# A change to a kernel

A Trainium2 kernel in raw Bass. Each change is traced through the code before it is run; then its result is given, and at the end why.

## The inputs

From the reference program:

~~~python
D_MODEL = 2048
BATCH = 1
SEQ = 512
DEPTH = 1
HEAD_DIM = 64
N_Q_HEADS = 16
N_KV_HEADS = 2
GROUP = N_Q_HEADS // N_KV_HEADS
WINDOW = 128
BLOCK = 128
ROT_DIM = HEAD_DIM // 4
ROPE_THETA = 500000.0
Q_W = N_Q_HEADS * HEAD_DIM
KV_W = N_KV_HEADS * HEAD_DIM
SSM_W = D_MODEL // 2
SSM_GC = 16
SSM_G = SSM_W // SSM_GC
SSM_P = 64
D_FF = 4 * D_MODEL
MIX_W = Q_W + SSM_W
IN_W = Q_W + 2 * KV_W + SSM_W + 2 * D_MODEL
EPS = 1e-6
kernel_name = "hybrid_swa_sink_s5_gated_block"
_drawn_inputs = setup_inputs
def setup_inputs(seed: int = 0) -> dict:
    key = jax.random.key(seed)
    ks = jax.random.split(key, 24)
    f32 = jnp.float32
    nrm = lambda k, shp, s: jax.random.normal(k, shp, f32) * s
    x = jax.random.normal(ks[0], (BATCH, SEQ, D_MODEL), f32)
    gain = lambda k: 1.0 + nrm(k, (DEPTH, D_MODEL), 0.02)
    n_idx = jnp.arange(SSM_P, dtype=f32)
    lam_re = -0.5 + nrm(ks[9], (DEPTH, SSM_G, SSM_P), 0.01)
    lam_im = jnp.pi * n_idx[None, None, :] + nrm(ks[10], (DEPTH, SSM_G, SSM_P), 0.01)
    log_dt = jax.random.uniform(ks[11], (DEPTH, SSM_G), f32, math.log(1e-3), math.log(1e-1))
    return {
        "x": x,
        "norm_mix_pre": gain(ks[1]),
        "norm_mix_post": gain(ks[2]),
        "norm_mlp_pre": gain(ks[3]),
        "norm_mlp_post": gain(ks[4]),
        "w_in": nrm(ks[5], (DEPTH, D_MODEL, IN_W), D_MODEL ** -0.5),
        "sinks": nrm(ks[6], (DEPTH, N_Q_HEADS), 0.5),
        "lam_re": lam_re,
        "lam_im": lam_im,
        "log_dt": log_dt,
        "b_re": nrm(ks[12], (DEPTH, SSM_G, SSM_P, SSM_GC), (2 * SSM_GC) ** -0.5),
        "b_im": nrm(ks[13], (DEPTH, SSM_G, SSM_P, SSM_GC), (2 * SSM_GC) ** -0.5),
        "c_re": nrm(ks[14], (DEPTH, SSM_G, SSM_GC, SSM_P), (2 * SSM_P) ** -0.5),
        "c_im": nrm(ks[15], (DEPTH, SSM_G, SSM_GC, SSM_P), (2 * SSM_P) ** -0.5),
        "d_skip": nrm(ks[16], (DEPTH, SSM_G, SSM_GC), 1.0),
        "w_glu": nrm(ks[17], (DEPTH, SSM_W, 2 * SSM_W), SSM_W ** -0.5),
        "w_branch": nrm(ks[18], (DEPTH, MIX_W, D_MODEL), (MIX_W // 2) ** -0.5),
        "w_out": nrm(ks[19], (DEPTH, D_MODEL, D_MODEL), D_MODEL ** -0.5),
        "w_up": nrm(ks[20], (DEPTH, D_MODEL, D_FF), D_MODEL ** -0.5),
        "w_down": nrm(ks[21], (DEPTH, D_FF, D_MODEL), D_FF ** -0.5),
    }
def setup_inputs(seed=0):
    import zlib
    import numpy as np
    out = dict(_drawn_inputs(seed))
    spreads = {}
    factors = {'norm_mix_pre': 2.876,
     'norm_mix_post': 3.72,
     'norm_mlp_pre': 14.307,
     'norm_mlp_post': 52.522,
     'sinks': 6.081,
     'lam_re': 200.0,
     'lam_im': 38.0,
     'log_dt': 39.944,
     'b_re': 52.896,
     'b_im': 52.96,
     'c_re': 52.76,
     'c_im': 53.168}
    for name, (base, spread) in spreads.items():
        noise = np.random.default_rng([zlib.crc32(name.encode()), seed]).standard_normal(out[name].shape)
        drawn = base * np.exp(spread * noise) if base else spread * noise
        out[name] = __import__('jax').numpy.asarray(drawn.astype(out[name].dtype))
    for name, factor in factors.items():
        out[name] = (out[name] * factor).astype(out[name].dtype)
    return out
~~~

## The kernel

This version passes the check below. Parts that the changes do not touch are left out, as marked.

~~~python
from contextlib import ExitStack
import numpy as np
import concourse.bass as bass
from concourse import mybir
F32 = mybir.dt.float32
F32R = mybir.dt.float32r
I32 = mybir.dt.int32
ALU = mybir.AluOpType
ACT = mybir.ActivationFunctionType
AX = mybir.AxisListType.X
P = 128
T = 512
D = 2048
FF = 4 * D
HEAD = 64
N_Q, N_KV = 16, 2
SSM_W, SSM_G, SSM_C, SSM_S = 1024, 64, 16, 64
ROT, THETA = 16, 500000.0
EPS = 1e-6
KT = D // P
CT = SSM_W // P
ST = SSM_G * SSM_S // P
NW = SSM_S * CT
RING = 4
EJ = 8
QC = T // 2
LC = QC // 2
N_SSM0, SSM_PER = 37, 7
NPOW = 9
TT_N = T // P
U_Q, U_U, U_GATE = 0, 20, 36
U_GLU, U_BR, U_OUT, U_UP = 100, 116, 148, 180
N_GROUP = FF // 512
# ... lines 34 to 40 stand in the diff
WIN = 192
LOG2E = 1.4426950408889634
LN2_HI, LN2_LO = 0.693359375, -2.12194440e-4
MAGIC = 12582912.0
EXP_COEF = [1 / 5040., 1 / 720., 1 / 120., 1 / 24., 1 / 6., 0.5, 1.0]
TWO_PI = (6.28125, 0.00193500518798828125, 3.0199159819e-7)
PI_SAFE = 3.1415925
class Count:
    def __init__(self, sem):
        self.sem, self.n, self.turn, self.per = sem, 0, None, 0
    def value(self):
        return self.n if self.turn is None else self.turn * self.per + self.n
    def enter(self, turn, first, per):
        self.turn, self.per, self.at = turn, per, self.n
        self.n -= first * per
    def leave(self, first, end):
        done = self.n + first * self.per - self.at
        assert done == self.per, f"{self.sem}: {done} a turn, {self.per} given"
        self.n = self.at + (end - first) * self.per
        self.turn, self.per = None, 0
# ... lines 61 to 66 stand in the diff
    base = (nc.sbuf_base + 31) // 32 * 32
    def at(name, shape, kib, dt=F32):
        return nc.alloc_sbuf_tensor_at(name, [P] + shape, dt, offset=base + int(kib * 1024))
    RAW = at("w_raw", [RING, 4, 256], 0)
    WH = at("w_hi", [RING, 4, 256], 16, F32R)
    WL = at("w_lo", [RING, 4, 256], 32, F32R)
    HH = at("h_hi", [KT, T], 48, F32R)
    HL = at("h_lo", [KT, T], 80, F32R)
    YH = at("y_hi", [CT, T], 144, F32R)
    YL = at("y_lo", [CT, T], 160, F32R)
    OSH = at("o_ssm_hi", [CT, T], 80, F32R)
    OSL = at("o_ssm_lo", [CT, T], 96, F32R)
    ML = at("m_lo", [KT, T], 144, F32R)
    XT = at("x", [KT, T], 112)
    U = at("u", [CT, T], 112)
    Q = at("q", [8, T], 128)
    MH = at("m_hi", [KT, T], 112, F32R)
    NPB = 12
    PB = at("probs", [NPB, 2, 256], 144)
    PTB = at("probs_t", [2, 2, 4, P], 168)
    ROPE = at("rope", [2, T], 168)
    KV = at("kv_raw", [2, T], 172)
# ... lines 89 to 107 left out
    CST = [at(f"c_stage{k}", [2, 4, 2, 32], kib) for k, kib in enumerate((188.75, 202.5))]
    E = [at(f"rotation{k}", [4, 2, LC], kib) for k, kib in enumerate((191, 170.125))]
    PT = [at("rotation_tmp0", [2 * T // 2], 202.5), at("rotation_tmp1", [T], 164.125)]
    UHL = at("u_hi_lo", [2, T], 174.125, F32R)
    V = at("states", [2, 4, 2, QC + 2], 144)
    M0 = at("prod_cos", [2, QC], 160.125)
    M1 = at("prod_sin", [2, QC], 162.125)
    GS = at("gate_stage", [2, T], 178.125)
    BW = [at(f"b_weights{k}", [2, 2, 2, P], kib) for k, kib in enumerate((195, 166.125))]
    OAH = at("o_attn_hi", [CT, T], 48, F32R)
    OAL = at("o_attn_lo", [CT, T], 64, F32R)
    SG = at("glu_gate", [T], 176)
    OT = at("glu_out", [T], 178)
    GA = at("gate_attn", [2, T], 180)
    GB = at("gate_ssm", [2, T], 184)
    TA = at("branch_attn", [2, T], 188)
    TB = at("branch_sum", [2, T], 192)
    Z = at("mixed", [TT_N, D], 80)
    HL2 = at("h2_lo", [2, KT, 2 * P], 80, F32R)
    HH2 = at("h2_hi", [2, KT, 2 * P], 48, F32R)
    HH2F = at("x1_squares_unused", [D], 152)
    JUNK = at("squares_unused", [TT_N, T], 72)
# ... lines 130 to 135 stand in the diff
    WHD = [at(f"wd_hi{k}", [4, T], kib, F32R) for k, kib in enumerate((16, 24, 64))]
    WLD = [at(f"wd_lo{k}", [4, T], kib, F32R) for k, kib in enumerate((32, 40, 191))]
    ACC = at("mlp_acc", [2, 7, 2, T], 48)
    AF = [at(f"a_first_group{k}", [4, 2, 256], kib) for k, kib in enumerate((112, 120, 128, 136, 168, 104))]
    AS = [at(f"a_second_group{k}", [3, 2, 256], kib) for k, kib in enumerate((144, 150, 156, 162, 176, 182))]
    PLAIN = [at(f"wd_plain{k}", [4, T], kib) for k, kib in enumerate((128, 136, 168, 104))]
    X1F = [at(f"x1_back{t}", [D], kib) for t, kib in enumerate((144, 152, 160, 176))]
    G3 = at("gain_row_last", [D], 0)
    JUNK2 = at("final_squares_unused", [2, T], 8)
    DG = at("rstd_diagonal", [TT_N, P], 192)
    RSTD = at("rstd", [T], 199)
    IDENT = at("ident", [P], 201)
    ONES = at("ones", [P], 202)
    RSTD2 = at("rstd_mlp", [T], 202.5)
    G1C = at("gain_row", [T], 204.5)
    SSQ = at("row_square_sums", [TT_N, 4], 206.5)
    ROW = at("row_scalars", [8, TT_N], 206.5625)
    PW = at("powers", [NPOW, 2, ST], 204.5)
    MAG = at("decay_squared", [ST], 206.75)
    GAIN = at("gain", [4, KT], 206.875)
    COLS = at("cols", [32], 207.125)
# ... lines 157 to 164 left out
    with ExitStack() as ctx:
        main = ctx.enter_context(nc.psum_tensor("main", [P, 4, T], F32))
        side = ctx.enter_context(nc.psum_tensor("side", [P, 4, T], F32))
        def sem(name):
            return ctx.enter_context(nc.semaphore(name))
        raw_landed = [sem(f"raw_landed{s}") for s in range(RING)]
        hi_ready, lo_ready, unit_done = sem("hi_ready"), sem("lo_ready"), sem("unit_done")
# ... lines 172 to 194 left out
            sem("c_done"), sem("y_read"), sem("y_ready"))
        c_landed, bs_landed, gate_ready, gate_stored = (
            [sem("c_landed0"), sem("c_landed1")], sem("bs_landed"), sem("gate_ready"), sem("gate_stored"))
        rot_ready, pool_step, start_ready = sem("rot_ready"), sem("pool_step"), sem("start_ready")
        coef_ready, coef_turned, rows_ready, coef_stored, coef_landed = (
            sem("coef_ready"), sem("coef_turned"), sem("rows_ready"), sem("coef_stored"), sem("coef_landed"))
        ca_ready, bst_ready, cb_done, cbt_ready = (
            sem("ca_ready"), sem("bst_ready"), sem("cb_done"), sem("cbt_ready"))
        yh_ready, yl_ready, oah_ready, oal_ready = (
            sem("yh_ready"), sem("yl_ready"), sem("oah_ready"), sem("oal_ready"))
        sig_ready, osh_ready, osl_ready = sem("sig_ready"), sem("osh_ready"), sem("osl_ready")
        ga_landed, gb_landed, br_ready, mh_ready, ml_ready = (
            sem("ga_landed"), sem("gb_landed"), sem("br_ready"), sem("mh_ready"), sem("ml_ready"))
        sq_ready, row_done, row_std, x1_ready, x1_stored = (
            sem("sq_ready"), sem("row_done"), sem("row_std"), sem("x1_ready"), [sem(f"x1_stored{t}") for t in range(TT_N)])
        xr_landed, g1_landed, g3_landed = (
            [sem(f"xr_landed{t}") for t in range(TT_N)], sem("g1_landed"), sem("g3_landed"))
        turned, h2h_ready, h2l_ready, row_mixed = (
            sem("turned"), sem("h2h_ready"), sem("h2l_ready"), sem("row_mixed"))
        x1sq_ready, diag_ready, spread_done, rstd2_ready = (
            sem("x1sq_ready"), sem("diag_ready"), sem("spread_done"), sem("rstd2_ready"))
# ... lines 216 to 224 stand in the diff
        x1_back, out_ready, out_stored = sem("x1_back"), sem("out_ready"), sem("out_stored")
        dve_step = sem("dve_step")
        def x1_count(t, k):
            whole = t + 1 if t % 2 == 0 else t + k // 4 + 1
            return whole + 3 * (t // 2)
        def out_banks(i):
            return main if i % 2 else side
        S11, S12, S21, S22, S4, S5, S7 = range(7)
        FIRST = ((0, 3, S21), (1, 2, S5), (2, 1, S22), (3, 0, S12))
        SECOND = ((0, 2, S4), (1, 1, S7), (2, 0, S11))
        def is_first(s):
            return PASSES[s // PER][2]
        def column_of(s):
            return PASSES[s // PER][1]
        def pair_of(s):
            return PASSES[s // PER][0] * PER + s % PER
        def products_of(s):
            return FIRST if is_first(s) else SECOND
        def opens(s):
            p = s // PER
            return p == 0 or PASSES[p - 1][1:] != PASSES[p][1:]
        def closes(s):
            p = s // PER
            return s % PER == PER - 1 and (p + 1 == len(PASSES) or PASSES[p + 1][1:] != PASSES[p][1:])
        first_at, n_done, n_closed = [], [], 0
        for s in range(N_SET):
            first_at.append(n_closed)
            n_done.append(2 * sum(not closes(x) for x in range(s)))
            n_closed += len(products_of(s)) if closes(s) else 0
        N_PROD, N_DONE = n_closed, 2 * sum(not closes(x) for x in range(N_SET))
        def first_product(s):
            return first_at[s]
        def is_fresh(s):
            return PASSES.index(next(p for p in PASSES if p[1:] == PASSES[s // PER][1:])) in (s // PER, s // PER - 1) and s < 5 * PER
# ... lines 259 to 265 stand in the diff
        raw_sets = [s for s in range(N_SET) if is_first(s) or not is_early(s)]
        def third_of(s):
            return seconds.index(s)
        def raw_of(s):
            return raw_sets.index(s)
        def used(s, half):
            if s >= N_SET:
                return wd_done, N_DONE + 2 * (s - N_SET) + half + 1
            if closes(s):
                return prod_done, first_product(s) + (2 if half == 0 else len(products_of(s)))
            return wd_done, n_done[s] + half + 1
        def weights_of(s):
            return slice(0, 3) if is_first(s) else slice(1, 4)
        def set_buffer(s):
            return (s % 2, s % 2, s % 2, s % 2, 2, 0)[max(0, s - N_SET + 2)] if s >= N_SET else s % 2
        def pair_sums(s):
            raw = RAWD[raw_of(s) % 3]
            return TS[s % 2], raw, raw[:, slice(1, 3) if is_first(s) else slice(0, 2)]
        def set_part(s, half):
            if s >= N_SET:
                return PLAIN[s - N_SET][:, 2 * half:2 * half + 2]
            if half == (1 if is_first(s) else 0):
                return TS[s % 2][:]
            return RAWD[raw_of(s) % 3][:, 1:3] if is_first(s) else T3[third_of(s) % 2][:].unsqueeze(1)
        def part_ops(s, half):
            return slice(2 * half, 2 * half + (1 if half and s < N_SET and not is_first(s) else 2))
# ... lines 292 to 316 left out
        def _(sp):
            for h, landed in enumerate((first_raw, raw_landed[0])):
                sp.dma_start(RAW[:, 0, 2 * h:2 * h + 2],
                             wstream[0].rearrange("p (k m) -> p k m", k=4)[:, 2 * h:2 * h + 2]).then_inc(landed, 16)
            for k in (2, 3):
                sp.dma_start(XT[:, k], xT[k]).then_inc(x_first[k], 16)
            for n in range(1, RING):
                if n >= 2:
                    sp.wait_ge(*x_pair(n))
                sp.dma_start(RAW[:, n], wstream[n].rearrange("p (k m) -> p k m", k=4)).then_inc(raw_landed[n], 16)
            with sp.Fori(1, N_UNIT // RING) as i:
                for s in range(RING):
                    sp.wait_ge(lo_ready, (i - 1) * RING + s + 1)
                    sp.dma_start(RAW[:, s], wstream[i * RING + s].rearrange("p (k m) -> p k m", k=4)
                                 ).then_inc(raw_landed[s], 16)
            for n, s in enumerate(raw_sets):
                if n == 0:
                    sp.wait_ge(lo_ready, N_UNIT - 4)
                elif n < 3:
                    sp.wait_ge(lo_ready, N_UNIT - 3 + n)
                else:
                    x = raw_sets[n - 3]
                    if not is_early(x):
                        sp.wait_ge(wd_sum, summed.index(x) + 1)
                    if is_first(x):
                        sp.wait_ge(wd_lo, 2 * x + 1)
                    else:
                        sp.wait_ge(wd_third, thirds.index(x) + 1)
                if n == PER:
                    sp.wait_ge(a_stored, 16 * N_PAIR)
                    sp.wait_ge(unit_done, N_UNIT)
                    for kk in (4, 5):
                        sp.dma_start(AF[kk][:], a_dram[kk][:, 0:4]).then_inc(ax_landed[kk], 16)
                if n == PER + 3:
                    for kk in (4, 5):
                        sp.dma_start(AS[kk][:], a_dram[kk][:, 4:7]).then_inc(ay_landed[kk], 16)
                r, w = slice(1 if is_early(s) else 0, 3), weights_of(s)
                sp.dma_start(RAWD[n % 3][:, r], wdown[column_of(s), pair_of(s)][:, w.start + r.start:w.stop]
# ... lines 355 to 361 stand in the diff
                sp.dma_start(X1F[t][:], x1_dram[t]).then_inc(x1_back, 16)
            n = 0
            for t, parts in enumerate((1, 1, 1, 2)):
                for cb in range(2):
                    x = (first_rows, scaled_rows)[cb](t)
                    for c in range(parts):
                        n += 1
                        sp.wait_ge(out_ready, n)
                        r = slice(c * (2 // parts), (c + 1) * (2 // parts))
                        sp.dma_start(out[t][:, cb * 1024 + r.start * T:cb * 1024 + r.stop * T].rearrange("p (n c) -> p n c", c=T),
                                     x[:, r]).then_inc(out_stored, 16)
            sp.wait_ge(out_stored, 16 * n)
        @block.gpsimd
        def _(pool):
            nc.gpsimd.memset(ONES[:], 1.0).then_inc(ones_set, 1)
            for k in range(3):
                pool.dma_start(tmp[k][:], params[k]).then_inc(par_landed, 16)
            for r in range(2, KT // 2):
                if r < 5:
                    pool.wait_ge(x_first[r - 1], 16)
                else:
# ... lines 383 to 396 left out
            for q in range(4):
                for g in range(2):
                    r = 32 * q + 16 * g
                    pool.dma_start(CW[r:r + 16].rearrange("p k (c s) -> p k c s", c=CT),
                                   coef_dram[:, :, q, g].unsqueeze(0).to_broadcast([16, 4, CT, SSM_S])
# ... lines 402 to 407 left out
            ptt = nc.gpsimd.tensor_tensor
            def rotation(c):
# ... lines 410 to 414 left out
                while n < LC:
                    k = n.bit_length()
                    pr, pi = (PW[:, k, x, tiles].unsqueeze(2).unsqueeze(3).to_broadcast([P, 4, 2, n]) for x in range(2))
                    by_sin = PT[min(c, 1)][:, 0:8 * n].rearrange("p (q r j) -> p q r j", q=4, r=2)
                    ptt(rot[:, :, :, n:2 * n], rot[:, :, :, 0:n], pr, ALU.mult)
                    plink(ptt(by_sin, rot[:, :, :, 0:n], pi, ALU.mult))
                    ptt(rot[:, :, 0, n:2 * n], rot[:, :, 0, n:2 * n], by_sin[:, :, 1], ALU.subtract)
                    ins = ptt(rot[:, :, 1, n:2 * n], rot[:, :, 1, n:2 * n], by_sin[:, :, 0], ALU.add)
# ... lines 423 to 437 left out
            def coef(k, c, width):
                x = AST[:, k, 4 * c:4 * c + 4]
                if width == 1:
                    return x.unsqueeze(2).to_broadcast([P, 4, 32])
                return x.unsqueeze(2).unsqueeze(3).to_broadcast([P, 4, 2, 32])
            def c_by_a(c):
# ... lines 444 to 446 left out
                ptt(ca, raw, coef(2, c, 2), ALU.mult)
                plink(ptt(t, raw, coef(3, c, 2), ALU.mult))
                ptt(ca[:, :, 0], ca[:, :, 0], t[:, :, 1], ALU.subtract)
                ptt(ca[:, :, 1], ca[:, :, 1], t[:, :, 0], ALU.add).then_inc(ca_ready, 1)
                pool.wait_ge(ca_ready, c + 1)
            def b_by_state(c):
# ... lines 453 to 456 left out
                ptt(BS[:, :, 0], BSR[:, :, 0], coef(0, c, 1), ALU.mult)
                ptt(BS[:, :, 1], BSR[:, :, 1], coef(4, c, 1), ALU.mult)
                plink(ptt(t, BSR[:], coef(1, c, 2), ALU.mult))
                ptt(BS[:, :, 0], BS[:, :, 0], t[:, :, 1], ALU.subtract)
                ptt(BS[:, :, 1], BS[:, :, 1], t[:, :, 0], ALU.subtract).then_inc(bst_ready, 1)
# ... lines 462 to 487 left out
            def load_gain(b):
                pool.dma_start(G1C[:], gain_rows[0:1, b * T:b * T + T].to_broadcast([P, T])).then_inc(g1_landed, 16)
            def load_x(t):
                pool.dma_start(XR[t][:], x_rows[t]).then_inc(xr_landed[t], 16)
            load_gain(0)
            for t in range(3):
                load_x(t)
            for b in range(1, 4):
                pool.wait_ge(bank_read, B_OUT + b)
                load_gain(b)
            pool.wait_ge(unit_done, U_OUT + 28)
            load_x(3)
            def block_sums(k):
                pool.wait_ge(a_ready, k + 1)
                ptt(OPS[:, 4:6], OPS[:, 1:3], OPS[:, 0:1].to_broadcast([P, 2, 256]), ALU.subtract)
                ptt(OPS[:, 6], OPS[:, 1], OPS[:, 3], ALU.subtract)
                ptt(OPS[:, 7:9], OPS[:, 0:3:2], OPS[:, 3:4].to_broadcast([P, 2, 256]), ALU.subtract).then_inc(sums_ready, 1)
            def store_blocks(k, n):
                pool.wait_ge(ops_lo, k + 1)
                pool.dma_start(a_dram[k][:, 0:n], STG[:, 0:n].bitcast(F32)).then_inc(a_stored, 16)
            def third_sum(s):
                n = third_of(s)
                raw = RAWD[raw_of(s) % 3]
                pool.wait_ge(wd_landed[raw_of(s) % 3], 16 * (raw_of(s) // 3 + 1))
# ... lines 512 to 517 stand in the diff
                x = ACC[:, 0, i]
# ... lines 519 to 529 stand in the diff
        @block.scalar
        def _(act):
            def hi(n, s, turns):
                act.wait_ge(raw_landed[s], turns * 16 + 16)
                if not isinstance(n, int) or n >= RING:
                    act.wait_ge(unit_done, n - (RING - 1))
                nc.scalar.activation(WH[:, s], RAW[:, s], ACT.Copy).then_inc(hi_ready, 1)
            def unit(n0, j, i=0, per=0):
                hi(i * per + (n0 + j), (n0 + j) % RING, i * (per // RING) + (n0 + j) // RING)
            act.dma_start(GAIN[:], gains.rearrange("p (a k) -> p a k", a=4)).then_inc(small_landed, 16)
            for k in range(2):
                act.dma_start(XT[:, k], xT[k]).then_inc(x_first[k], 16)
            def h_hi(ks):
                for k in ks:
                    if k < 4:
                        act.wait_ge(x_first[k], 16)
                    elif k % 2 == 0:
                        act.wait_ge(*x_pair(k // 2))
                    nc.scalar.activation(HH[:, k], XT[:, k], ACT.Copy, scale=GAIN[:, 0, k:k + 1]).then_inc(xh_ready, 1)
            def x_square(n):
                if n >= 2:
                    act.wait_ge(xsum_step, 1)
# ... lines 552 to 556 left out
            act.wait_ge(raw_landed[0], 16)
# ... lines 558 to 809 left out
            def plain_hi(k):
                act.wait_ge(a_ready, k + 1)
                if k >= 1:
                    act.wait_ge(a_stored, 16 * k)
                if k < N_PAIR - 2:
                    nc.scalar.activation(STG[:, 0:7:6, 0], OPS[:, 0:4:3], ACT.Copy).then_inc(ops_hi, 1)
                else:
                    nc.scalar.activation(STG[:, 0:4, 0], OPS[:, 0:4], ACT.Copy).then_inc(ops_hi, 1)
            def sums_hi(k):
                if k < N_PAIR - 2:
                    act.wait_ge(sums_ready, k + 1)
                    nc.scalar.activation(STG[:, 1:6, 0], OPS[:, 4:9], ACT.Copy).then_inc(ops_hi, 1)
            def load_first(k):
                act.wait_ge(a_stored, 16 * (k + 1))
                act.dma_start(AF[k % PER][:], a_dram[k][:, 0:4]).then_inc(ax_landed[k % PER], 16)
            def load_second(k):
                act.wait_ge(a_stored, 16 * (k + 1))
                act.dma_start(AS[k % PER][:], a_dram[k][:, 4:7]).then_inc(ay_landed[k % PER], 16)
            plain_hi(0)
            for h in range(1, N_GROUP):
                for j in range(8):
                    unit(U_UP + 8 * h, j)
                    if h == 1 and j == 0:
                        sums_hi(0)
                    if j in (1, 5):
# ... lines 835 to 841 stand in the diff
                if s < 2:
                    act.wait_ge(unit_done, N_UNIT - 3 + 2 * s + half)
                elif s == N_SET + 2:
                    act.wait_ge(block_ready, 8)
                elif s == N_SET + 3:
                    act.wait_ge(*used(N_SET, half))
# ... lines 848 to 858 stand in the diff
            down_hi(0, 0)
            down_hi(0, 1)
            down_hi(1, 0)
            down_hi(1, 1)
            plain_hi(N_PAIR - 1)
            def first_copy(s, j):
                k = first_product(s) + j
                act.wait_ge(prod_done, k + 1)
                nc.scalar.activation(ACC[:, column_of(s), products_of(s)[j][2]], prod_banks(k), ACT.Copy
                                     ).then_inc(prod_read, 1)
            for s in range(N_SET + 2):
                n = len(products_of(s)) if s < N_SET and closes(s) and is_fresh(s) else 0
                for half, js in enumerate((range(0, min(2, n)), range(2, n))):
                    for j in js:
                        first_copy(s, j)
                    down_hi(s + 2, half)
                if s < N_SET and s // (2 * PER) % 2 == 1:
                    k = (s // (4 * PER) + 1) * PER + s % PER
                    if is_first(s) and k < N_PAIR:
                        load_first(k)
                    elif not is_first(s) and k < N_PAIR - 2:
                        load_second(k)
# ... lines 881 to 907 left out
        def _(v):
# ... lines 909 to 917 left out
            def lo(n, s):
                v.wait_ge(hi_ready, n + 1)
                tt(WL[:, s], RAW[:, s], WH[:, s].bitcast(F32), ALU.subtract).then_inc(lo_ready, 1)
            def unit(n0, j, i=0, per=0):
                lo(i * per + (n0 + j), (n0 + j) % RING)
            def pair(b):
                return main[:, 2 * (b % 2):2 * (b % 2) + 2]
            def both(ap):
                return ap.unsqueeze(1).to_broadcast([P, 2, T])
            def h_lo(ks):
                for k in ks:
                    v.wait_ge(xh_ready, k + 1)
                    stt(out=HL[:, k], in0=XT[:, k], scalar=GAIN[:, 0, k:k + 1],
                        in1=HH[:, k].bitcast(F32), op0=ALU.mult, op1=ALU.subtract).then_inc(xl_ready, 1)
# ... lines 932 to 983 left out
            def coefficients_end():
# ... lines 985 to 990 left out
                link(tt(A[10], A[10], A[9], ALU.subtract))
# ... lines 992 to 999 left out
            def b_bar():
# ... lines 1001 to 1008 left out
                link(tt(br, br, t1, ALU.subtract))
                link(tt(bi, bi, cr, ALU.mult))
                link_to(tt(bi, bi, t2, ALU.add), bb_ready, 1)
            def b_even():
# ... lines 1013 to 1020 left out
                tt(er, er, t1, ALU.subtract)
                link_to(tt(ei, ei, t2, ALU.add), b1_ready, 1)
            def powers(part):
                t1, t2 = A[8], A[9]
                for k in range(1, 5) if part == 1 else range(5, NPOW):
# ... lines 1026 to 1028 left out
                    tt(PW[:, k, 0], t1, t2, ALU.subtract)
                    link(stt(out=PW[:, k, 1], in0=c_, scalar=2.0, in1=s_, op0=ALU.mult, op1=ALU.mult))
            def rotation_start(part):
# ... lines 1032 to 1034 left out
                for k in (0, 1) if part == 0 else range(2, EJ.bit_length() - 1):
# ... lines 1036 to 1039 left out
                    pr = PW[:, k + 1, 0].unsqueeze(2).to_broadcast([P, ST, n])
                    pi = PW[:, k + 1, 1].unsqueeze(2).to_broadcast([P, ST, n])
                    tt(t1, er, pr, ALU.mult)
                    link(tt(t2, ei, pi, ALU.mult))
                    link(tt(E0[:, :, 0, n:2 * n], t1, t2, ALU.subtract))
# ... lines 1045 to 1077 left out
            def mask_scores(a):
# ... lines 1079 to 1083 left out
                mask = mask.unsqueeze(1).to_broadcast([P, 2, r.stop - r.start])
                return stt(out=probs(a % NPB, a // 4), in0=side[:, 0:2, r],
                           scalar=HEAD ** -0.5, in1=mask, op0=ALU.mult, op1=ALU.min).then_inc(scores_read, 1)
            def maxima(g, half):
                v.wait_ge(scores_read, 4 * g + 2 * half + 2)
                a = (4 * g + 2 * half) % NPB
                mx = MX[:, g % 2, 4 * half:4 * half + 4].rearrange("p (a h) -> p a h", a=2)
# ... lines 1091 to 1095 left out
            def maxima_done(g):
# ... lines 1097 to 1099 left out
                tt(SMK[:, g % 2], sinks, mx, ALU.subtract)
# ... lines 1101 to 1114 left out
            def b_lo(k):
                v.wait_ge(bh_ready, k + 1)
                x, e = ((BB, 1), (BE, 0))[k]
                link_to(tt(BC[:, :, 1, e], x[:], BC[:, :, 0, e].bitcast(F32), ALU.subtract), bl_ready, k + 1)
# ... lines 1119 to 1122 left out
            tt(WL[:, 0, 0:2], RAW[:, 0, 0:2], WH[:, 0, 0:2].bitcast(F32), ALU.subtract).then_inc(first_lo, 1)
# ... lines 1124 to 1126 left out
            tt(WL[:, 0, 2:4], RAW[:, 0, 2:4], WH[:, 0, 2:4].bitcast(F32), ALU.subtract).then_inc(lo_ready, 1)
# ... lines 1128 to 1180 left out
            def rotate_in(c, q):
                s = c * 4 + q
                e, x = E[c % 2], V[:, c % 2, q]
                cos_, nsin = (e[:, q, r].unsqueeze(1).to_broadcast([P, 4, LC]) for r in range(2))
# ... lines 1185 to 1197 left out
                tt(x[:, 0, 1:1 + QC], M0[:, 0], M1[:, 1], ALU.subtract)
                mark(tt(x[:, 1, 1:1 + QC], M0[:, 1], M1[:, 0], ALU.add))
            def scans(c):
                x = V[:, c % 2]
                def scan(q, r, k, first):
                    a = x[:, q, r, 1 + k * LC:1 + (k + 1) * LC]
                    m = MAG[:, 4 * c + q:4 * c + q + 1].to_broadcast([P, LC])
# ... lines 1205 to 1217 left out
                link(tt(CY[:, 5], CY[:, 2], CY[:, 3], ALU.subtract))
# ... lines 1219 to 1222 left out
            def rotate_back(c, q):
                s = c * 4 + q
                e, x = E[c % 2], V[:, c % 2, q]
                cos_, nsin = (e[:, q, r].unsqueeze(1).unsqueeze(1).to_broadcast([P, 2, 2, LC]) for r in range(2))
# ... lines 1227 to 1234 left out
                tt(x[:, 1, 1:1 + QC], M1[:, 0], M0[:, 1], ALU.subtract).then_inc(state_ready, 1)
# ... lines 1236 to 1248 left out
            def u_lo(c):
                v.wait_ge(uh_ready, c + 1)
                tt(UHL[:, 1].rearrange("p (two j) -> p two j", two=2), U[:, c].rearrange("p (j two) -> p two j", two=2),
                   UHL[:, 0].bitcast(F32).rearrange("p (two j) -> p two j", two=2), ALU.subtract).then_inc(ul_ready, 1)
            def y_lo(c):
                v.wait_ge(yh_ready, c + 1)
                tt(YL[:, c], U[:, c], YH[:, c].bitcast(F32), ALU.subtract).then_inc(yl_ready, 1)
# ... lines 1256 to 1294 left out
            def glu_lo(b):
                v.wait_ge(osh_ready, b + 1)
                link_to(tt(OSL[:, b], OT[:], OSH[:, b].bitcast(F32), ALU.subtract), osl_ready, b + 1)
            for j in range(2, 16):
# ... lines 1299 to 1305 left out
                if j in (4, 6):
                    for k in range(2 * j - 8, 2 * j - 4):
                        v.wait_ge(oah_ready, k + 1)
                        tt(OAL[:, k], Q[:, k], OAH[:, k].bitcast(F32), ALU.subtract).then_inc(oal_ready, 1)
# ... lines 1310 to 1318 left out
            def branch_lo(p):
                v.wait_ge(mh_ready, p + 1)
                t = bass.ds(p * 2, 2)
                link_to(tt(ML[:, t], TB[:], MH[:, t].bitcast(F32), ALU.subtract), ml_ready, p + 1)
# ... lines 1323 to 1374 left out
            def h2_lo(p, c):
# ... lines 1376 to 1378 left out
                for i in range(2):
                    k = 2 * c + i
                    ins = stt(out=HL2[:, p, k], in0=side[:, c % 4, 2 * i * P:2 * i * P + 2 * P],
                              scalar=GAIN[:, 2, k:k + 1], in1=HH2[:, p, k].bitcast(F32),
                              op0=ALU.mult, op1=ALU.subtract)
# ... lines 1384 to 1418 left out
            def plain_lo(k):
                if k < N_PAIR - 2:
                    v.wait_ge(ops_hi, 2 * k + 1)
                    tt(STG[:, 0:7:6, 1], OPS[:, 0:4:3], STG[:, 0:7:6, 0].bitcast(F32), ALU.subtract)
                else:
                    v.wait_ge(ops_hi, N_PAIR - 1 + k)
                    link_to(tt(STG[:, 0:4, 1], OPS[:, 0:4], STG[:, 0:4, 0].bitcast(F32), ALU.subtract), ops_lo, k + 1)
            def sums_lo(k):
                if k < N_PAIR - 2:
                    v.wait_ge(ops_hi, 2 * k + 2)
                    link_to(tt(STG[:, 1:6, 1], OPS[:, 4:9], STG[:, 1:6, 0].bitcast(F32), ALU.subtract), ops_lo, k + 1)
# ... lines 1430 to 1453 left out
            def two_sums(s):
                o, raw, pair_ = pair_sums(s)
                one = raw[:, 0:1] if is_first(s) else raw[:, 2:3]
                v.wait_ge(wd_landed[raw_of(s) % 3], 16 * (raw_of(s) // 3 + 1))
                if s >= 2:
                    v.wait_ge(wd_lo, 2 * s - 2)
                elif s == 1:
                    v.wait_ge(lo_ready, N_UNIT)
                tt(o[:], one.to_broadcast([P, 2, T]), pair_, ALU.add).then_inc(wd_sum, 1)
            def down_lo(s, half):
                v.wait_ge(wd_hi, 2 * s + half + 1)
                r, b = part_ops(s, half), set_buffer(s)
                tt(WLD[b][:, r], set_part(s, half), WHD[b][:, r].bitcast(F32), ALU.subtract).then_inc(wd_lo, 1)
            def gather(s, j):
                k, slot = first_product(s) + j, products_of(s)[j][2]
                o = ACC[:, column_of(s), slot]
# ... lines 1470 to 1472 left out
            COMBINE = ((S22, S12, ALU.add), (S22, S21, ALU.subtract), (S12, S5, ALU.add), (S22, S11, ALU.add),
                       (S21, S4, ALU.add), (S11, S4, ALU.add), (S11, S7, ALU.add), (S11, S5, ALU.subtract))
            def combine(cb, i):
                o, y, op = COMBINE[i]
                x = ACC[:, cb]
                v.wait_ge(prod_read, N_PROD - (7 if cb == 0 else 0) - (3 if i < 3 else 0))
                if i:
                    v.wait_ge(block_ready, 8 * cb + i)
                tt(x[:, o], x[:, o], x[:, y], op).then_inc(block_ready, 1)
            if not is_early(0):
                two_sums(0)
            down_lo(0, 0)
            if not is_early(1):
# ... lines 1486 to 1488 left out
            if not is_early(2):
                two_sums(2)
            up(N_PAIR - 1)
            down_lo(1, 1)
            plain_lo(N_PAIR - 1)
            for s in range(N_SET):
                if s + 3 < N_SET and not is_early(s + 3):
                    two_sums(s + 3)
                n = len(products_of(s)) if closes(s) and not is_fresh(s) else 0
                for half, js in enumerate((range(0, min(n, 2)), range(2, n))):
                    for j in js:
                        gather(s, j)
                    down_lo(s + 2, half)
                p, kk = s // PER - (len(PASSES) - 4), s % PER
                if p in (1, 3) and kk < 3:
                    combine(p // 2, kk)
                if p == 2 and kk < 5:
                    combine(0, 3 + kk)
            for half in range(2):
                down_lo(N_SET + 2, half)
            for i in range(3, 8):
                combine(1, i)
            for half in range(2):
                down_lo(N_SET + 3, half)
# ... lines 1513 to 1524 left out
            def rows_out(t, cb, r=slice(0, 2)):
                x = (first_rows, scaled_rows)[cb](t)[:, r]
                y = X1F[t][:, cb * 1024 + r.start * T:cb * 1024 + r.stop * T].rearrange("p (n c) -> p n c", c=T)
# ... lines 1528 to 1556 left out
            for cb in range(2):
                for c in range(2):
                    rows_out(t, cb, slice(c, c + 1))
        @block.tensor
        def _(pe):
            mm = nc.tensor.matmul
            def product(n, s, banks, m0, xh, xl, k0, first, last, between=None, ready=None, halves=False):
                if halves:
                    pe.wait_ge(first_lo, 1)
                else:
                    pe.wait_ge(lo_ready, n + 1)
                for k in range(4):
                    if halves and k == 2:
                        pe.wait_ge(lo_ready, n + 1)
# ... lines 1571 to 1606 left out
            def attention(slot, k):
                for g in group_of(slot, N_SLOT0 + 3) if k == 0 else ():
# ... lines 1609 to 1616 left out
                    else:
                        for h in range(2):
# ... lines 1619 to 1623 left out
                            for b, d in enumerate(heads):
                                mm(outs[b], wide[b][:, d], PTB[:, b, 0, :, q], start=True, stop=False)
                            for b, d in enumerate(heads):
# ... lines 1627 to 1676 left out
            def bu(c):
# ... lines 1678 to 1689 left out
                for r in range(2):
                    for e in range(2):
                        for k, (wp, up_) in enumerate(((0, 0), (1, 0), (0, 1))):
# ... lines 1693 to 1697 left out
            def cb(c):
# ... lines 1699 to 1724 left out
            for n in range(U_GATE, U_GLU):
# ... lines 1726 to 1731 left out
                for c in ssm_at(n, 4):
                    cb(c)
# ... lines 1734 to 1757 left out
            def product_rows(n, s, banks, xh, xl, k0, first, last):
                pe.wait_ge(lo_ready, n + 1)
# ... lines 1760 to 1798 left out
            for t in range(TT_N):
                for j in range(4):
                    if t == 0:
                        pe.wait_ge(lo_ready, n0 + j + 1)
# ... lines 1803 to 1807 left out
                    elif j == 3:
# ... lines 1809 to 1812 left out
            def half_product(p, j):
                pe.wait_ge(lo_ready, U_UP + j + 1)
# ... lines 1815 to 1835 left out
            for h in range(N_GROUP):
                for j in range(4 if h == 0 else 0, 8):
                    if h == 0 and j == 4:
                        pe.wait_ge(bank_read, B_UP)
                    elif j % 4 == 0:
# ... lines 1841 to 1851 left out
            def down_product(s, j, o):
                kk = s % PER
                op, a, _ = products_of(s)[j]
                x = (AF if is_first(s) else AS)[kk].bitcast(F32R)
                for q in range(2):
                    ins = down_mm(o[:, q], x, a, slice(q * P, q * P + P), WHD[s % 2][:, op], WLD[s % 2][:, op],
                                  kk == 0 and opens(s), closes(s))
                return ins
            for s in range(N_SET):
                n = len(products_of(s))
                for j in range(n):
                    k = first_product(s) + j
                    if j in (0, 2):
                        pe.wait_ge(wd_lo, 2 * s + j // 2 + 1)
                    if j == 0 and s // PER % 4 < 2:
                        pe.wait_ge((ax_landed if is_first(s) else ay_landed)[s % PER], 16 * (s // (4 * PER) + 1))
                    if s % PER == 0 and opens(s) and k >= 4:
                        pe.wait_ge(prod_read, k - 3)
                    elif s % PER == 0 and opens(s) and k >= 2:
# ... lines 1871 to 1874 left out
                    elif j in (1, n - 1):
# ... lines 1876 to 1881 left out
            s = N_SET
            pe.wait_ge(ax_landed[0], 16 * (N_ROUND + 1))
            for kh in range(2):
                pe.wait_ge(wd_lo, 2 * s + kh + 1)
# ... lines 1886 to 1891 left out
            pe.wait_ge(ax_landed[1], 16 * (N_ROUND + 1))
            pe.wait_ge(wd_lo, 2 * s + 4)
# ... lines 1894 to 1898 left out
            pe.wait_ge(wd_lo, 2 * s + 8)
            for t in range(TT_N):
                for n in range(2):
                    if n == 0:
                        pe.wait_ge(prod_read, N_PROD + t + 1)
                    for kk in range(2):
                        for kh in range(2):
                            ins = plain(s + 2 + kk, kh, 2 * (t // 2) + n, t % 2, plain_banks(t)[:, n],
                                        kk + kh == 0, kk + kh == 2)
# ... lines 1908 to 1921 left out
def stream(w_in, w_glu, w_branch, w_out, w_up):
# ... lines 1923 to 1938 left out
    assert len(g) == N_UNIT
    return np.stack(g)
def down_sets(w):
    t = w.reshape(N_PAIR, 2, P, 2, 2, T)
# ... lines 1943 to 1946 left out
def shape_constants():
    half = ROT // 2
    inv = np.float32(THETA) ** (-np.arange(half, dtype=np.float32) * np.float32(2.0) / np.float32(ROT))
    ang = np.arange(T, dtype=np.float32)[None, :] * inv[:, None].astype(np.float32)
    cos, sin = np.ones((P, T), np.float32), np.zeros((P, T), np.float32)
    for h in (0, HEAD):
        for d in range(half):
            for e in (d, d + half):
# ... lines 1955 to 1966 left out
def padded_c(re, im):
    out = np.zeros((CT, 2, SSM_S, 4, 2, 2, SSM_C), np.float32)
    for r, c in enumerate((re, im)):
# ... lines 1970 to 1973 left out
def b_by_states(re, im):
    out = np.zeros((CT, 2, SSM_S, 4, 2, 2, SSM_C), np.float32)
    for r, b in enumerate((re, im)):
# ... lines 1977 to 1980 left out
def kernel(**inputs):
# ... lines 1982 to 1990 left out
    arrays = {
        "wstream": stream(one["w_in"], one["w_glu"], one["w_branch"], one["w_out"], one["w_up"]),
        "wdown": down_sets(one["w_down"]),
# ... lines 1994 to 2008 left out
    args = [nc.dram_tensor(k, v.shape, mybir.dt.from_np(v.dtype), kind="ExternalInput").ap()
            for k, v in arrays.items()]
    out = nc.dram_tensor("out_t", (TT_N, P, D), F32, kind="ExternalOutput").ap()
# ... lines 2012 to 2014 left out
~~~

## The check

Each version is built for the chip and then run in the instruction-level simulator with its race detector on. The run must end, and the outputs must be finite and agree with the reference within bounds. A version can fail by a data race, a semaphore race, a deadlock, NaN or inf, wrong values, a read of memory that it has not written, or a refusal by the build. The simulator fills memory that was never written with NaN and refuses most reads of bytes that still belong to an earlier tile. The race detector takes semaphore waits and drains, with what follows from them, as order. Queue order serves between TensorE's matmuls and transposes, except in the row-tile case below; on another engine it does not order a compute instruction's write after an earlier compute instruction's read, whatever the distance. It also counts as data races, when nothing orders them, two engines on one PSUM bank and 32-partition quadrant, reads included; two matmuls from different row tiles of one tiling mode into one bank and quadrant; and two Pool instructions in which different Q7 cores both read or both write the same 16 partitions, the cores being counted from each operand's start partition. A wait on an engine's compute instruction covers its earlier compute instructions. Most reads of SBUF or PSUM bytes last written under another tensor's name are refused, padding included.

## Change 1, to the kernel above

~~~diff
--- before.py
+++ after.py
@@ -34,7 +34,9 @@
 N_UNIT = U_UP + 8 * N_GROUP
 N_PAIR = FF // 256
 N_ROUND, PER, N_SET = 5, 6, 120
-PASSES = [(r,) + p for r in range(N_ROUND) for p in ((0, True), (0, False), (1, True), (1, False))[::-1 if r % 2 else 1]]
+PASSES = [(r,) + p for r in range(N_ROUND) for p in ((0, True), (0, False), (1, True), (1, False))]
+EARLY = [(0, 0, k) for k in range(3)] + [(r, cb, 3) for r in range(4) for cb in range(2) if r + cb]
+EARLY += [(1, 0, 0), (2, 0, 0)] + [(4, cb, k) for cb in range(2) for k in range(PER)]
 B_GATE, B_GLU, B_BR, B_OUT, B_UP = 9, 25, 33, 49, 53
 B_END = B_UP + N_PAIR
 N_SLOT0 = 24
@@ -61,6 +63,7 @@
 def build(nc, wstream, wdown, xT, x_rows, gains, gain_rows, params, b_rows, b_state, c_pad, consts, cols, out):
     gate_dram = nc.dram_tensor("gate_scratch", [16, P, 2 * T], F32, kind="Internal").ap()
     a_dram = nc.dram_tensor("a_scratch", [N_PAIR, P, 7, 2, 256], F32, kind="Internal").ap()
+    sums_dram = nc.dram_tensor("weight_sums", [len(EARLY), P, 5, T], F32, kind="Internal").ap()
     x1_dram = nc.dram_tensor("x1_scratch", [TT_N, P, D], F32, kind="Internal").ap()
     b_dram = nc.dram_tensor("b_scratch", [P, CT, 2, 2, 2, SSM_S], F32, kind="Internal").ap()
     coef_dram = nc.dram_tensor("coef_scratch", [4, CT, 4, 2, SSM_S], F32, kind="Internal").ap()
@@ -130,6 +133,8 @@
     XR = [at(f"x_rows{t}", [D], kib) for t, kib in enumerate((176, 184, 192, 112))]
     OPS = at("a_blocks", [9, 256], 168)
     STG = at("a_blocks_hi_lo", [7, 2, 256], 177, F32R)
+    SRAW = [at(f"early_raw{k}", [4, T], kib) for k, kib in enumerate((112, 120))]
+    SSUM = [at(f"early_sums{k}", [5, T], kib) for k, kib in enumerate((128, 138))]
     RAWD = [at(f"wd_raw{k}", [3, T], kib) for k, kib in enumerate((191, 0, 6))]
     TS = [at(f"wd_sums{k}", [2, T], kib) for k, kib in enumerate((197, 12))]
     T3 = [at(f"wd_third{k}", [T], kib) for k, kib in enumerate((204.5, 188))]
@@ -216,9 +221,12 @@
         a_ready, sums_ready, ops_hi, ops_lo, a_stored = (
             sem("a_ready"), sem("sums_ready"), sem("ops_hi"), sem("ops_lo"), sem("a_stored"))
         ax_landed, ay_landed = [sem(f"ax_landed{k}") for k in range(PER)], [sem(f"ay_landed{k}") for k in range(PER)]
-        wd_landed, plain_landed = [sem(f"wd_landed{k}") for k in range(3)], [sem(f"plain_landed{k}") for k in range(4)]
+        wd_landed = [sem(f"wd_landed{k}") for k in range(3)]
         wd_sum, wd_third, wd_hi, wd_lo, wd_done = (
             sem("wd_sum"), sem("wd_third"), sem("wd_hi"), sem("wd_lo"), sem("wd_done"))
+        early_landed, early_stored = (
+            [sem("early_landed0"), sem("early_landed1")], [sem("early_stored0"), sem("early_stored1")])
+        early_ready = sem("early_ready")
         prod_done, prod_read, block_ready = sem("prod_done"), sem("prod_read"), sem("block_ready")
         tail_done, row_sum, fsq_ready, scaled, fb_ready, fstd_ready = (
             sem("tail_done"), sem("row_sum"), sem("fsq_ready"), sem("scaled"), sem("fb_ready"), sem("fstd_ready"))
@@ -259,7 +267,7 @@
         def prod_banks(k):
             return (side if k % 4 < 2 else main)[:, 2 * (k % 2):2 * (k % 2) + 2]
         def is_early(s):
-            return False
+            return (PASSES[s // PER][0], column_of(s), s % PER) in EARLY
         seconds = [s for s in range(N_SET) if not is_first(s)]
         summed = [s for s in range(N_SET) if not is_early(s)]
         thirds = [s for s in seconds if not is_early(s)]
@@ -355,7 +363,7 @@
                              ).then_inc(wd_landed[n % 3], 16)
             sp.wait_ge(prod_done, N_PROD - 3)
             for s in range(4):
-                sp.dma_start(PLAIN[s][:], wdown[s // 2, N_PAIR - 2 + s % 2]).then_inc(plain_landed[s], 16)
+                sp.dma_start(PLAIN[s][:], wdown[s // 2, N_PAIR - 2 + s % 2]).then_inc(raw_landed[s], 16)
             sp.wait_ge(prod_done, N_PROD)
             sp.dma_start(G3[:], gain_rows[1:2].to_broadcast([P, D])).then_inc(g3_landed, 16)
             for t in range(TT_N):
@@ -512,6 +520,35 @@
                 if n >= 2:
                     pool.wait_ge(wd_lo, 2 * seconds[n - 2] + 2)
                 ptt(T3[n % 2][:], raw[:, 0], raw[:, 1], ALU.subtract).then_inc(wd_third, 1)
+            def load_sums(s):
+                u = EARLY.index((PASSES[s // PER][0], column_of(s), s % PER))
+                if s == 1:
+                    pool.wait_ge(lo_ready, N_UNIT)
+                elif s >= 2:
+                    pool.wait_ge(wd_lo, 2 * s - 2)
+                pool.dma_start(TS[s % 2][:], sums_dram[u][:, 0:2] if is_first(s) else sums_dram[u][:, 2:4]
+                               ).then_inc(early_landed[s % 2], 16)
+                if not is_first(s):
+                    n = third_of(s)
+                    if n >= 2:
+                        pool.wait_ge(wd_lo, 2 * seconds[n - 2] + 2)
+                    pool.dma_start(T3[n % 2][:], sums_dram[u][:, 4]).then_inc(early_stored[n % 2], 16)
+            def early_load(n):
+                r, cb, kk = EARLY[n]
+                if n >= 2:
+                    pool.wait_ge(early_ready, n - 1)
+                pool.dma_start(SRAW[n % 2][:], wdown[cb, r * PER + kk]).then_inc(early_landed[n % 2], 16)
+            def early_sums(n):
+                b12, b11, b21, o = SRAW[n % 2][:, 0:1], SRAW[n % 2][:, 1:3], SRAW[n % 2][:, 3:4], SSUM[n % 2]
+                pool.wait_ge(early_landed[n % 2], 16 * (n // 2 + 1))
+                if n >= 2:
+                    pool.wait_ge(early_stored[n % 2], 16 * (n // 2))
+                ptt(o[:, 0:2], b12.to_broadcast([P, 2, T]), b11, ALU.add)
+                ptt(o[:, 2:4], b21.to_broadcast([P, 2, T]), b11, ALU.add)
+                ptt(o[:, 4], SRAW[n % 2][:, 1], SRAW[n % 2][:, 2], ALU.subtract).then_inc(early_ready, 1)
+            def early_store(n):
+                pool.wait_ge(early_ready, n + 1)
+                pool.dma_start(sums_dram[n], SSUM[n % 2][:]).then_inc(early_stored[n % 2], 16)
             def by_gain(i):
                 pool.wait_ge(fsq_ready, 2 * i + 2)
                 pool.wait_ge(g3_landed, 16)
@@ -519,11 +556,25 @@
                 ptt(x, x, G3[:, i % 2 * T:i % 2 * T + T].unsqueeze(1).to_broadcast([P, 2, T]), ALU.mult).then_inc(scaled, 1)
             for k in range(N_PAIR - 2):
                 block_sums(k)
+                if k == 0:
+                    early_load(0)
+                    early_load(1)
+                if 1 <= k <= len(EARLY):
+                    early_sums(k - 1)
+                    early_store(k - 1)
+                    if k + 1 < len(EARLY):
+                        early_load(k + 1)
                 store_blocks(k, 7)
-            for k in range(N_PAIR - 2, N_PAIR):
-                store_blocks(k, 4)
-            for s in range(N_SET):
-                if not is_first(s):
+            store_blocks(N_PAIR - 2, 4)
+            for b in range(2):
+                pool.wait_ge(early_stored[b], 16 * ((len(EARLY) + 1 - b) // 2))
+            load_sums(0)
+            load_sums(1)
+            store_blocks(N_PAIR - 1, 4)
+            for s in range(2, N_SET):
+                if is_early(s):
+                    load_sums(s)
+                elif not is_first(s):
                     third_sum(s)
             for i in range(4):
                 by_gain(i)
@@ -835,7 +886,10 @@
                         plain_hi(2 * h - 1 + j // 4)
                     if j in (2, 6):
                         sums_hi(2 * h - 1 + j // 4)
-                    if h == 4 and j >= 4:
+                    if h == 14 and j == 4:
+                        for b in range(2):
+                            act.wait_ge(early_stored[b], 16 * ((len(EARLY) + 1 - b) // 2))
+                    if h == 14 and j >= 4:
                         load_first(j - 4)
                         load_second(j - 4)
             def down_hi(s, half):
@@ -848,11 +902,16 @@
                 else:
                     act.wait_ge(*used(s - 2, half))
                 if s >= N_SET:
-                    act.wait_ge(plain_landed[s - N_SET], 16)
+                    act.wait_ge(raw_landed[s - N_SET], 16 * (N_UNIT // RING + 1))
+                elif half == (1 if is_first(s) else 0) and is_early(s):
+                    act.wait_ge(early_landed[s % 2], 16 * len(EARLY) // 2 + 16 * sum(is_early(x) for x in range(s % 2, s + 1, 2)))
                 elif half == (1 if is_first(s) else 0):
                     act.wait_ge(wd_sum, summed.index(s) + 1)
                 elif half == 0:
                     act.wait_ge(wd_landed[raw_of(s) % 3], 16 * (raw_of(s) // 3 + 1))
+                elif is_early(s):
+                    n = third_of(s)
+                    act.wait_ge(early_stored[n % 2], 16 * len(EARLY) // 2 + 16 * sum(is_early(seconds[x]) for x in range(n % 2, n + 1, 2)))
                 else:
                     act.wait_ge(wd_third, thirds.index(s) + 1)
                 nc.scalar.activation(WHD[set_buffer(s)][:, part_ops(s, half)], set_part(s, half), ACT.Copy).then_inc(wd_hi, 1)
~~~

### Trace

1. Hunks in order.
- `PASSES` loses its reversal; `EARLY` has 3+7+2+12 = 24 entries.
- `sums_dram` is [24, P, 5, 512].
- `SRAW` takes 112-128 KiB and `SSUM` 128-148.
- `plain_landed` (4 semaphores) goes; `early_landed`, `early_stored` (2 each) and `early_ready` come.
- `is_early` becomes real, which alters `summed`, `thirds` and `raw_sets`.
- The `PLAIN` loads count on `raw_landed`.
- Pool gains `load_sums`, `early_load`, `early_sums` and `early_store`, and a new loop order.
- Act moves the first AF/AS loads from h=4 to h=14, behind `early_stored`.
- `down_hi` gains three waits.

2. `PASSES`: each round is now (0,T),(0,F),(1,T),(1,F). No adjacent passes match, so every pass opens and closes, and `N_PROD` = 10·4+10·3 = 70. Are all ACC slots first copied and then added? `is_fresh` holds for passes 0-3: p=4 has first index 0, not in (4,3). Those four passes cover both columns and all seven slots. Pass 4 holds products k=14..17; at its opening PE waits `prod_read, k - 3`, ending at 14, so all of Act's copies are done before any `prod_done` that `gather` takes. The two engines that increment `prod_read` are therefore ordered. The inner lines of `gather` are left out.

3. Banks: `prod_banks(k)` cycles through four two-bank areas, and `prod_read, k - 3` means product k-4 was read. PE set s+1 needs `down_lo(s+1)`, issued one DVE iteration before the gathers of s. No cycle arises. `combine(0, 0..2)` runs in pass 17 and waits for 70-7-3 = 60, which is exactly the end of pass 16 (k=56..59).

4. A loads: Act reloads in passes 2 and 3 of a round, after `used(s, half)`; PE waits in passes 0 and 1 for 16·(round+1). Pass 0 uses `ax_landed` and pass 1 `ay_landed`, once each. Round 4 gives k=30, 31 into AF[0], AF[1], matching `16 * (N_ROUND + 1)`.

5. Early values: `down_sets` gives four parts. A first set adds part 0 to parts 1-2; a second adds part 3 to parts 1-2 and takes part 1 minus part 2. `early_sums` writes the same into 0:2, 2:4 and 4. The shapes [P,1,T] broadcast to [P,2,T] are legal on Pool, in SBUF, and all operands start at partition 0, so each core keeps its own 16 partitions. The three outputs are disjoint and none is read by Pool afterwards.

6. Early rotation. n=0,1: loads at k=0. k=1: sums 0, store 0, then `early_load(2)`, which waits `early_ready` 1, so SRAW[0] is read. n=2: `early_landed[0]` 32, `early_stored[0]` 16, so SSUM[0] is stored. n=23 at k=24: landed[1] 192, stored[1] 176. Only one DMA per semaphore is in flight; the Trainium skill's DMA page warns against two sharing one, and here the earlier full count is awaited before the next issue.

7. What lay at 112-148 before? MH and ML were read by PE; `early_load(0)` follows `a_ready` 1, which rests on later PE work. XR[3] at 112-120 was read for x1, on which the up product depends. Is a DMA store of x1 still reading XR[3]? The lines that raise `x1_stored` or wait on it are left out, so its source and its wait cannot be shown. The former first writer, `load_first(0)`, showed no such wait in its printed lines either. This stays an open risk, not a finding.

8. AF[0..3] and AS[0..3] lie over SRAW/SSUM. At h=14, j=4 Act waits both `early_stored` at 16·12 = 192: (24+1)//2 and 24//2 are both 12. Could this block? At j=1 Act passed `plain_hi(27)`, needing `a_stored` 16·27, and Pool issued all early stores before `store_blocks(24)`. No cycle there.

9. Pool tail: `store_blocks(30)`, then waits for all early stores, so reads of `sums_dram` follow its writes. `load_sums(0)` fills TS[0] (197-201); `load_sums(1)` waits `lo_ready, N_UNIT`, covering ring slot 3 at 12-16. Act's `plain_hi(31)` needs only 31 stores, all issued before these loads; `store_blocks(31)` comes after them and is needed first by SP at n=6. Does `down_lo(0,1)` precede `plain_lo(30)` on DVE? That order is in omitted lines; the printed part shows only `plain_lo(N_PAIR - 1)` among the down work, which suggests 30 is earlier.

10. Reuse of TS: `load_sums(s)` waits `wd_lo` 2s-2, which is `down_lo(s-2, 1)`, after both halves and so after Act's and DVE's reads. In the other direction, `two_sums(3)` waits `wd_lo` 4, the end of set 1. Act's count 192 + 16·(early sets of that parity) gives 208 for set 0 and 224 for set 2. Set 2's increments come after `wd_lo` 2, hence after Act's wait for 208.

11. T3: sets 6 and 7 have n=0, 1 and are early, so no `wd_landed` wait stands before the write. T3[1] (188-190) overlaps STG (177-191), which store 29 reads in full. Is that a race? `load_sums(7)` waits `wd_lo` 12, `down_lo(5,1)`, which follows Act's `down_hi(5,1)`; Act earlier passed `plain_hi(31)` with `a_stored` 496, 31 stores. So store 29 had landed. T3[0] overlaps G1C, used before the up phase. Set 8 (n=2) waits 14, set 6's end. Act's 192 + 16·count matches these DMAs, and Act's h=14 wait at 192 is ordered before the first of them.

12. `raw_sets`: 0..5, 9, 10, 11, 12... An early first set loads parts 1:3 into RAWD[:, 1:3], which is all that half 0 reads. n=3 waits `wd_lo` 1; n=6 (set 9) waits set 3. At n=9 (set 12) AS[4], AS[5] are loaded for PE sets 10, 11, after x=9: `wd_sum` and `wd_third` of set 9. Those need `wd_lo` 16, set 7, and not set 10. No deadlock. Pool reaches `third_sum(9)` after `load_sums(8)`, which needs `wd_lo` 14.

13. `raw_landed`: N_UNIT = 308, 77 turns a slot, so the plain load makes 78·16, as `N_UNIT // RING + 1` says. Slot 0's split first load gives one 16 to `first_raw` and one here. The loads follow `prod_done` N_PROD-3, after every ring wait. AF[2..5], under PLAIN, were last read in the last first pass, which that value covers.

14. Semaphores: 4 leave and 5 arrive, a net of one; the total cannot be formed from the printed lines.

15. Nothing printed fails. The riskiest new access is the T3[1] DMA over STG, closed by `act.wait_ge(a_stored, 16 * k)` in `plain_hi(31)` through `wd_lo` 12. What remains is the unseen wait on the x1 store against `early_load(0)`, which would be a data race. The forecast is a pass.

Verdict before the run: it passes the check (chance of passing: 73 in 100).

### Result

The version passed the check. It also gave the right result on a Trainium2 chip.

## Why change 1 passed

A near version deadlocked:

~~~text
DeadlockException: Deadlock detected!
simulate(): machine quiescent with 10 timeline(s) still parked — deadlock:
  Core 0: DVE waits for ACT, ACT waits for PL, PL waits for DVE.
  The program has branches, so an instruction said to be still to come may never run.
  Core 0: DVE is stuck at I-6922 (TensorTensor, kernel.py:1523): wd_hi (Sem234) is 1 and must be >= 2. ACT I-3387 (Activation, kernel.py:915) would add 1, but ACT is stuck at it; 246 more instructions would add to it.
[cut]
~~~

From that version to this one:

~~~diff
--- before.py
+++ after.py
@@ -566,9 +566,11 @@
                         early_load(k + 1)
                 store_blocks(k, 7)
-            for k in range(N_PAIR - 2, N_PAIR):
-                store_blocks(k, 4)
+            store_blocks(N_PAIR - 2, 4)
             for b in range(2):
                 pool.wait_ge(early_stored[b], 16 * ((len(EARLY) + 1 - b) // 2))
-            for s in range(N_SET):
+            load_sums(0)
+            load_sums(1)
+            store_blocks(N_PAIR - 1, 4)
+            for s in range(2, N_SET):
                 if is_early(s):
                     load_sums(s)
~~~

It could most easily have broken in the order of the Pool queue. Sets 0 and 1 are early, so Act's `down_hi(0, 1)` waits on `early_landed[0]` for 208, an increment that only the DMA in `load_sums(0)` makes; `down_hi(1, 1)` likewise needs `load_sums(1)`. `store_blocks(N_PAIR - 1, 4)` waits `ops_lo` 32. That comes from `plain_lo(N_PAIR - 1)`, which DVE issues after `down_lo(0, 0)` and `down_lo(1, 1)`.

The near version placed both last stores ahead of every `load_sums`. Its message shows DVE with `wd_hi` at 1 and needing 2, the wait of `down_lo(0, 1)`. ACT is stuck at the activation that would add it. Of 2·124 = 248 such activations, one is done, one is stuck and 246 remain, as printed. The printed part of the message names no PL instruction. It is the wait in `store_blocks(31)`: Pool's code up to `store_blocks(30)` is the same in the version that passed, and `ops_lo` 32 lies on DVE behind the stuck `down_lo(0, 1)`.

Here `load_sums(0)` and `load_sums(1)` stand before that store, so the loop is cut. They need the early stores, issued already, and `lo_ready, N_UNIT`. `load_sums(2)` may follow the store, since Act calls `down_hi(2, 0)` after `plain_hi(N_PAIR - 1)`. The rule comes from the code and the message: a queue stopped at a wait issues nothing behind it.

The trace in hindsight. The forecast was right. Step 8 is false in a detail: of `AS[0..3]` only `AS[0]` (144-150 KiB) lies over `SSUM`, which ends at 148, so for the other three the `early_stored` wait is merely stronger than needed. Step 1 miscounts slightly: `down_hi` gains two waits, and a third replaces the one on `plain_landed`. Neither slip bears on the forecast. Step 9 decided it, but only in part. It noted that `store_blocks(31)` "comes after them" and that `plain_hi(31)` needs 31 stores. It never asked what the opposite order does: `ops_lo` 32 needs DVE past `down_lo(1, 1)`, which needs both loads.

Its remark that `plain_lo(30)` comes earlier was a guess on left-out lines. The run settles it, since otherwise `store_blocks(30)` would have held up `load_sums(0)`. Steps 2 and 7 also rested on left-out lines. The simulator run reported no race for step 7's doubt about the x1 store and `early_load(0)`, and the build accepted step 14's open semaphore total. The forecast named the T3[1] DMA over STG as the riskiest place, not this queue order.

To carry over. When a queue that stores one stage's results also starts to load the next stage's operands, check for each store's wait whether the engine it waits on must first consume a load placed behind that store.
